# A change to a kernel

A Trainium2 kernel in raw Bass. Each change is traced through the code before it is run; then its result is given, and at the end why.

## The inputs

From the reference program:

~~~python
D_MODEL = 1024
BATCH = 1
SEQ = 512
DEPTH = 1
CTX_LEN = 256
GRID_W = 64
D_MIX = D_MODEL
RW_WIDTH = D_MIX // 2
RW_HEAD = 64
RW_HEADS = RW_WIDTH // RW_HEAD
DECAY_LORA = 64
AAA_LORA = 64
MLA_WIDTH = D_MIX - RW_WIDTH
MLA_HEADS = 8
QK_NOPE = 64
QK_ROPE = 32
QK_DIM = QK_NOPE + QK_ROPE
V_HEAD = MLA_WIDTH // MLA_HEADS
Q_LORA = 384
KV_LORA = 256
AXIS_DIM = QK_ROPE // 2
ROPE_THETA = 10000.0
Q_BLOCK = 128
NORM_EPS = 1e-6
LNX_EPS = 64e-5
ATTN_SCALE = QK_DIM ** -0.5
N_SHIFT = 3 * RW_WIDTH + 2 * DECAY_LORA + 2 * AAA_LORA
MLA_LAT = Q_LORA + KV_LORA + QK_ROPE
D_IN = N_SHIFT + RW_WIDTH + MLA_LAT + MLA_WIDTH
SPLITS = (N_SHIFT, N_SHIFT + RW_WIDTH, N_SHIFT + RW_WIDTH + MLA_LAT)
DEPTH_2 = 4
N_MIXERS = 3
HEAD_DIM = 64
MIX_WIDTH = D_MODEL
A_HEADS = 16
A_KV_HEADS = 4
A_GROUP = A_HEADS // A_KV_HEADS
A_IN = A_HEADS * HEAD_DIM + 2 * A_KV_HEADS * HEAD_DIM + MIX_WIDTH
B_HEADS = MIX_WIDTH // HEAD_DIM
WIN_H = 8
WIN_W = 16
C_HEADS = MIX_WIDTH // (2 * HEAD_DIM)
def setup_inputs(seed=0):
    out = dict(first_inputs(seed))
    for name, value in second_inputs(seed + 1).items():
        if name != "x":
            out[name + "_2"] = value
    return out
def setup_inputs(seed=0):
    import zlib
    import numpy as np
    out = dict(_drawn_inputs(seed))
    spreads = {}
    factors = {'ada_b': 3.98,
     'norm_g': 3.642,
     'rw_w2': 8.0,
     'rw_a0': 8.0,
     'rw_kk': 7.687,
     'rw_ka': 8.0,
     'rw_lnx_g': 8.0,
     'rw_lnx_b': 8.0,
     'mla_q_norm_g': 8.0,
     'mla_kv_norm_g': 8.0,
     'mla_w_uq': 4.961,
     'norm_g_2': 8.0,
     'ada_b_2': 7.901,
     'a_q_g_2': 8.0,
     'a_k_g_2': 8.0,
     'b_q_g_2': 8.0,
     'b_k_g_2': 8.0,
     'b_rpb_2': 8.0,
     'c_q_g_2': 8.0,
     'c_k_g_2': 8.0,
     'c_lam_q1_2': 64.0,
     'c_lam_k1_2': 64.0,
     'c_lam_q2_2': 7.788,
     'c_lam_k2_2': 22.007,
     'c_subln_g_2': 8.0}
    for name, (base, spread) in spreads.items():
        noise = np.random.default_rng([zlib.crc32(name.encode()), seed]).standard_normal(out[name].shape)
        drawn = base * np.exp(spread * noise) if base else spread * noise
        out[name] = jnp.asarray(drawn.astype(out[name].dtype))
    for name, factor in factors.items():
        out[name] = (out[name] * factor).astype(out[name].dtype)
    return out
~~~

## The kernel

This version passes the check below. Parts that the changes do not touch are left out, as marked.

~~~python
import math
from contextlib import ExitStack, contextmanager
import numpy as np
import concourse.bass as bass
from concourse import mybir
F32 = mybir.dt.float32
ALU = mybir.AluOpType
ACT = mybir.ActivationFunctionType
AX = mybir.AxisListType.X
P = 128
D = 1024
KT = D // P
SEQ, CTX = 512, 256
XT, CT = SEQ // P, CTX // P
NT = XT + CT
TOK = SEQ + CTX
GRID = 64
EPS = 1e-6
WCOLS = 512
RW = 512
HEAD = 64
PAIRS = RW // P
CH = 64
XC, CC = SEQ // CH, CTX // CH
# ... lines 25 to 27 left out
Q_LORA, KV_LORA, QK_ROPE, QK_NOPE = 384, 256, 32, 64
QK = QK_NOPE + QK_ROPE
MH = 8
# ... lines 31 to 45 left out
MASKS = ["up", "low", "up_i", "low_i"] + [f"up{m}" for m in LEVELS] + [f"low{m}" for m in LEVELS] + ["eye"]
# ... lines 47 to 63 left out
    inv = (10000.0 ** (-np.arange(0, axis, 2, dtype=np.float32) / np.float32(axis))).astype(np.float32)
# ... lines 65 to 83 left out
def wide(ap, axis, n):
    a = ap.unsqueeze(axis)
    shape = list(a.shape)
    shape[axis] = n
    return a.broadcast_to(shape)
SLOTS = 14
# ... lines 90 to 92 left out
    def tick(self, n=1):
        self.count += n
        return self.sem, n
    def now(self):
        return self.sem, self.count
    def at(self, n):
        return self.sem, self.base + n
class Weights:
    SLOTS = 2
# ... lines 102 to 104 left out
        self.loaded = [prog.counter(f"weights_loaded{i}") for i in range(self.SLOTS)]
# ... lines 106 to 123 left out
    def get(self, eng, again=None):
        n = self.next if again is None else again
        if again is None:
            self.next += 1
        _, rows, width = self.chunks[n]
        eng.wait_ge(self.loaded[n % self.SLOTS].sem, 16 * (n // self.SLOTS + 1))
        return self.slots[n % self.SLOTS][:, 0:rows * width].rearrange("p (k n) -> p k n", k=rows)
    def release(self, *uses):
        self.through.append(uses)
class Program:
    def __init__(self, nc, args, out, upto=None):
        self.nc, self.args, self.out, self.upto = nc, args, out, upto
# ... lines 136 to 141 left out
    def counter(self, name):
        if name not in self.counters:
            self.counters[name] = Counter(self.stack.enter_context(self.nc.semaphore(name)))
        return self.counters[name]
    def bank(self, i, n=1):
        return self.psum[:, 512 * i:512 * (i + n)]
# ... lines 148 to 152 left out
            def local(name, shape):
                return st.enter_context(self.nc.sbuf_tensor(f"{name}_{self.stages}", shape, F32))
# ... lines 155 to 161 left out
    params_loaded, x_loaded, derived, chained, eye_loaded = (pr.counter(n) for n in (
        "params_loaded", "x_loaded", "init_derived", "init_chained", "eye_loaded"))
# ... lines 164 to 167 left out
    init, lam = 0.8 - 0.6 * math.exp(-0.3 * 2), pr.lam
# ... lines 169 to 180 left out
        def _(act):
            act.wait_ge(*params_loaded.at(16))
            act.activation(pr.silu_c[:, :], pr.par[:, 0:32], ACT.Exp, scale=-1.0).then_inc(*derived.tick())
            act.wait_ge(*lam_dots.at(1))
            act.activation(lam[:, 2:4], lam[:, 0:2], ACT.Exp).then_inc(*lam_exps.tick())
        @block.gpsimd
        def _(pool):
            pool.memset(pr.ones[:, :], 1.0)
# ... lines 189 to 191 left out
            def link(ins):
                steps[0] += 1
                ins.then_inc(*chained.tick())
                dve.wait_ge(*chained.at(steps[0]))
# ... lines 196 to 218 left out
    last = {}
# ... lines 220 to 228 left out
        last[v] = done
# ... lines 230 to 236 left out
def mod_operands(pr, dve, silu_w, pick, block, step):
    dve.memset(silu_w[:, :, :], 0.0).then_inc(*step.tick())
    dve.reduce_sum(pick[:, :], pr.eye[:, :].rearrange("p (j c) -> p c j", j=4)[:, 0:2, :], AX)
    dve.wait_ge(*step.at(1))
    dve.tensor_copy(silu_w[:, :, 0:2],
                    pr.silu_c[:, 16 * block:16 * block + 16].rearrange("p (v k) -> p k v", v=2))\
        .then_inc(*step.tick())
def mod_row_sums(pe, ps, silu_w, w):
    for h in range(2):
        for j in range(4):
            k = 4 * h + j
            last = pe.matmul(ps[32 * j:32 * j + 32, :], silu_w[:, k, :], w[:, k, :],
                             start=(h == 0), stop=(h == 1))
    return last
def mod_columns(pe, ps, rows, pick):
    for f in range(4):
        last = pe.matmul(ps[:, 2 * f:2 * f + 2], rows[:, P * f:P * f + P], pick[:, :], start=True, stop=True)
    return last
# ... lines 255 to 258 left out
    multiplied, copied, turned, operands = (pr.counter(s) for s in (
        "mod_multiplied", "mod_copied", "mod_turned", "mod_operands"))
    with pr.stage() as (block, local):
        silu_w, pick = local("silu_wide", [P, KT, 32]), local("pick_rows", [P, 2])
# ... lines 263 to 290 left out
        def _(act):
            for c in range(6):
                act.wait_ge(*multiplied.at(c + 1))
                if c >= 2:
                    act.wait_ge(*turned.at(c - 1))
                act.activation(rows[:, c % 2, :], pr.bank(c % 2), ACT.Copy).then_inc(*copied.tick())
        @block.vector
        def _(dve):
            mod_operands(pr, dve, silu_w, pick, 0, operands)
            dve.wait_ge(*turned.at(6))
            dve.tensor_copy(pr.mod_sums[:, :, :], pr.bank(2)[:, 0:48].rearrange("p (f v) -> p f v", v=2))
        @block.sync
        def _(sync):
            pr.weights.send(sync)
            sync.wait_ge(*pr.counter("x_loaded").now())
def norm_stage(pr, x, tiles, out_t, bias_col, g_col):
    squared, rooted, scaled, turned, moved_a, moved_v, chained = (pr.counter(n) for n in (
        "norm_squared", "norm_rooted", "norm_scaled", "norm_turned", "norm_moved_a", "norm_moved_v", "norm_chained"))
# ... lines 309 to 311 left out
        square = local("square", [P, D])
        ss = local("sum_squares", [P, NT])
        power = local("minus_half", [P, NT])
        root = local("root", [P, NT])
# ... lines 316 to 358 left out
            def scale(i):
                dve.wait_ge(*rooted.at(i + 1))
                if i >= 2:
                    dve.wait_ge(*turned.at(i - 1))
                dve.tensor_scalar(xn[:, i % 2, :], x[:, tiles[i], :], root[:, i:i + 1], None, ALU.mult)\
                    .then_inc(*scaled.tick())
# ... lines 365 to 388 left out
        def _(sync):
            pr.weights.send(sync)
def rows_to(ap, partitions):
    return ap.partition_broadcast(partitions)
# ... lines 393 to 399 left out
    units = []
# ... lines 401 to 410 left out
     v_copied, z_gated, z_read, chained, pool_chained) = (pr.counter(s) for s in (
         "gains_loaded", "in_tables", "in_projected", "in_squared", "in_summed", "in_rooted", "in_normed",
         "in_crossed", "in_rotated", "in_turned", "in_moved", "in_v_copied", "in_z_gated", "in_z_read", "in_chained",
         "in_pool_chained"))
# ... lines 415 to 418 left out
        square = local("square", [P, 1, WCOLS])
        sums = local("sums", [P, 2, 8])
        half = local("minus_half", [P, 8])
        root = local("root", [P, 2, 8])
# ... lines 423 to 639 left out
        def _(sync):
            sync.dma_start(gains[:, 0, :], rows_to(gq[row], P)).then_inc(*g_loaded.tick(16))
            sync.dma_start(gains[:, 1, :], rows_to(gk[row], P)).then_inc(*g_loaded.tick(16))
            pr.weights.send(sync)
def pair_units(pairs):
    units, groups = [], []
# ... lines 646 to 648 left out
        groups.append(dict(dst=pair["dst"], last=len(units) - 1, z=[t["z"] for t in pair["tiles"]]))
    return units, groups
def pair_attention_stage(pr, pairs, next_mod):
    (scored, maxed, exped, filled, emptied, summed, scaled, mixed, finished, operands) = (pr.counter(s) for s in (
        "at_scored", "at_maxed", "at_exped", "at_turned", "at_moved_a", "at_chained", "at_weighted", "at_mixed",
        "at_stored", "mod_operands"))
    units, groups = pair_units(pairs)
    n = len(units)
    TURN, OUT = pr.bank(6), pr.bank(7)
    steps = range(-2, n + 1)
    mod_rows_at = {(c + 1) * n // 7: c for c in range(6 if next_mod else 0)}
    mod_cols_at = {at + 1: c for at, c in mod_rows_at.items()}
    def parts(i):
        return -(-2 * (units[i]["keys"] // P) // 4)
    fills = {}
# ... lines 664 to 673 left out
        prob = local("prob", [P, 3, 2, TOK])
        prob_t = local("prob_t", [P, 2, 12, P])
        gate_t = local("gate_t", [P, SEQ])
        neg_max = local("neg_max", [P, 4, 2])
        total = local("total", [P, 4, 2])
        inv = local("inv_total", [P, 4, 2])
# ... lines 680 to 682 left out
        def score(i, m, a=0, b=TOK):
            slot = (2 * i + m) % 3
            return pr.bank(2 * slot, 2)[:, a:b]
# ... lines 686 to 810 left out
            def do_max(i, m):
                keys = units[i]["keys"]
                dve.wait_ge(*scored.at(2 * i + m + 1))
                dve.tensor_reduce(neg_max[:, i % 4, m:m + 1], score(i, m, 0, keys), AX, ALU.max, negate=True)\
                    .then_inc(*maxed.tick())
            def do_inverse(i):
                dve.wait_ge(*exped.at(2 * i + 2))
                if i >= 4:
                    dve.wait_ge(*scaled.at(i - 3))
                dve.reciprocal(inv[:, i % 4, :], total[:, i % 4, :]).then_inc(*summed.tick())
# ... lines 821 to 832 left out
                dve.tensor_tensor(groups[group]["dst"], OUT[:, 0:width], gate_t[:, 0:width], ALU.mult)\
# ... lines 834 to 847 left out
        def _(pool):
            for i in range(n):
                pool.wait_ge(*summed.at(i + 1))
                z = units[i]["z"].rearrange("p (m f) -> p m f", m=2)
                pool.tensor_tensor(z, z, wide(inv[:, i % 4, :], 2, 64), ALU.mult).then_inc(*scaled.tick())
        @block.sync
        def _(sync):
            pr.weights.send(sync)
def attention_stage(pr, units, finish, windows=False, q_t=None, lam=None, next_mod=False):
    (scored, maxed, exped, weighted, turned, moved_a, moved_v, mixed, stored) = (pr.counter(s) for s in (
        "at_scored", "at_maxed", "at_exped", "at_weighted", "at_turned", "at_moved_a", "at_moved_v", "at_mixed",
        "at_stored"))
    table_loaded = [pr.counter("table_loaded0"), pr.counter("table_loaded1")]
    masked, window_loaded = pr.counter("table_masked"), pr.counter("window_loaded")
    slots_per_head = sum(x["head"] == 0 and x["tile"] < XT for x in units)
    odd_copied, spread_out = pr.counter("odd_copied"), pr.counter("queries_spread")
    chained, mod_step, mod_taken = pr.counter("at_chained"), pr.counter("at_mod_step"), pr.counter("mod_taken")
# ... lines 865 to 867 left out
    TURN = 2
# ... lines 869 to 873 left out
    MOD_BUFS = 1 if MOD_UNITS >= 8 else 2
# ... lines 875 to 879 left out
        prob = local("prob", [P, 3, TOK])
        prob2 = local("second_prob", [P, 2, TOK]) if maps == 2 else None
        prob_t = local("prob_t", [P, 2, NT, P])
        neg_max = local("neg_max", [P, 4, 4])
        total = local("total", [P, 4, 4])
        inv = local("inv_total", [P, 4, 2])
# ... lines 886 to 897 left out
        def score(s, a=0, b=TOK):
            return pr.bank(2 * (s % SB), 2)[:, a:b]
# ... lines 900 to 902 left out
        def out_ps(u, a, b):
            return pr.bank(5 + 2 * (u % 2))[:, 384 + a:384 + b]
# ... lines 905 to 1007 left out
            def link(ins):
                steps[0] += 1
                ins.then_inc(*chained.tick())
                dve.wait_ge(*chained.at(steps[0]))
# ... lines 1012 to 1060 left out
                    dve.scalar_tensor_tensor(units[u]["dst"], out_ps(u, 0, dv), inv[:, u % 4, 0:1],
                                             units[u]["dst"], ALU.mult, ALU.mult).then_inc(*stored.tick())
                else:
                    dve.tensor_copy(units[u]["dst"], out_ps(u, 0, dv)).then_inc(*stored.tick())
# ... lines 1065 to 1126 left out
        def _(sync):
            pr.weights.send(sync)
def layer_out_stage(pr, src, tiles, x, m_t=None):
    (turned, moved_a, moved_v, projected, gated, added) = (pr.counter(s) for s in (
        "out_turned", "out_moved_a", "out_moved_v", "out_projected", "out_gated", "out_added"))
# ... lines 1132 to 1137 left out
        gate = local("gate", [P, 2, D])
# ... lines 1139 to 1214 left out
        def _(sync):
            pr.weights.send(sync)
# ... lines 1217 to 1232 left out
def first_block(pr, upto=99):
# ... lines 1234 to 1260 left out
        layer_out_stage(pr, None, list(range(XT)), pr.X, m_t=mix_t)
    pr.rope = pr.keep("rope64", [P, 2, NT, 64])
    final_norm_stage(pr)
def shift_stage(pr, us, gate_s):
    projected, copied, shifted, chained, cleared, tanhed, gated = (pr.counter(n) for n in (
        "sh_projected", "sh_copied", "sh_shifted", "sh_chained", "sh_cleared", "sh_tanh", "sh_gated"))
# ... lines 1267 to 1338 left out
        def _(sync):
            pr.weights.send(sync)
def rwkv_load_stage(pr, masks, lora, ones, lnx):
    a = pr.args
    loaded = pr.counter("rw_loaded")
# ... lines 1344 to 1357 left out
        def _(dve):
            dve.memset(ones[:, :], 1.0)
# ... lines 1360 to 1384 left out
def rwkv_prepare_stage(pr, p, us, lora, ones, b):
    (squared, norms, rooted, spread, kk_done, lora_done, exp_done, rate_done, summed, exps, used,
     chained, act_chained, pool_chained, prods, bonus_ps, bonus_out) = (pr.counter(n) for n in (
         "pp_squared", "pp_norms", "pp_rooted", "pp_spread", "pp_kk", "pp_lora", "pp_exp", "pp_rate",
         "pp_summed", "pp_exps", "pp_used", "pp_chained", "pp_act_chained", "pp_pool_chained",
         "pp_prods", "pp_bonus", "pp_bonus_out"))
# ... lines 1391 to 1398 left out
    with pr.stage() as (block, local):
# ... lines 1400 to 1402 left out
        half = local("minus_half", [P, 2 * NT])
# ... lines 1404 to 1411 left out
        def _(act):
            act.activation(sq[:, :], k, ACT.Square, scale=kk_w).then_inc(*squared.tick())
            for d in range(2):
                if d:
                    act.wait_ge(*used.at(1))
                for j, dst in enumerate((dec, rate)):
                    bias = pr.half_w0a0[:, 8 * j + 4 * d + p:8 * j + 4 * d + p + 1]
# ... lines 1419 to 1438 left out
        def _(pool):
            pool.memset(half[:, :], -0.5).then_inc(*pool_chained.tick())
            pool.wait_ge(*pool_chained.at(1))
            pool.wait_ge(*chained.at(1))
            pool.tensor_tensor(norm[:, :], norm[:, :], half[:, :], ALU.pow).then_inc(*rooted.tick())
# ... lines 1444 to 1485 left out
            def link(ins):
                steps[0] += 1
                ins.then_inc(*chained.tick())
                dve.wait_ge(*chained.at(steps[0]))
# ... lines 1490 to 1529 left out
        def _(sync):
            sync.dma_start(resets[:, :, :], pr.args["resets"]).then_inc(*resets_loaded.tick(16))
            pr.weights.send(sync)
# ... lines 1533 to 1572 left out
        def _(dve):
            for i in v_jobs:
                job = jobs[i]
                dve.wait_ge(*multiplied.at(i + 1))
                mask = wide(masks[:, MASKS.index(job[5]), :], 1, len(job[2]))
                dve.tensor_tensor(out(job), ps(i, job), mask, ALU.mult).then_inc(*taken_v.tick())
        @block.scalar
        def _(act):
            for i in a_jobs:
                job = jobs[i]
                act.wait_ge(*multiplied.at(i + 1))
                act.activation(out(job), ps(i, job), ACT.Copy).then_inc(*taken_a.tick())
def rwkv_inverse_stage(pr, p, masks, b):
# ... lines 1586 to 1590 left out
    with pr.stage() as (block, local):
# ... lines 1592 to 1607 left out
        def _(dve):
            eye = masks[:, MASKS.index("eye"), :]
# ... lines 1610 to 1752 left out
        def _(act):
            for n in range(CC, NC):
                act.wait_ge(*y_done.at(n - CC + 1))
                for d in range(2):
                    last = act.activation(b["y"][:, d, orders[d][n], :], ps(4, d), ACT.Copy)
                last.then_inc(*y_out.tick())
def rwkv_finish_stage(pr, p, masks, lnx, b, gate_s, mix_t):
    chained, ready, rooted, squared, turned, pool_chained = (pr.counter(n) for n in (
        "rf_chained", "rf_ready", "rf_rooted", "rf_squared", "rf_turned", "rf_pool_chained"))
    with pr.stage() as (block, local):
        stat = local("stat", [P, 4, XC])
        square = local("y_square", [P, XC, HEAD])
# ... lines 1765 to 1767 left out
            def link(ins):
                steps[0] += 1
                ins.then_inc(*chained.tick())
                dve.wait_ge(*chained.at(steps[0]))
# ... lines 1772 to 1789 left out
        def _(pool):
            pool.memset(stat[:, 2, :], -0.5).then_inc(*pool_chained.tick())
            pool.wait_ge(*pool_chained.at(1))
            pool.wait_ge(*squared.at(1))
            pool.tensor_tensor(stat[:, 3, :], stat[:, 1, :], stat[:, 2, :], ALU.pow).then_inc(*rooted.tick())
# ... lines 1795 to 1803 left out
def mla_branch(pr, mix_t):
    with ExitStack() as st:
        def buf(name, shape):
            return st.enter_context(pr.nc.sbuf_tensor(name, shape, F32))
        q_t, k_t = buf("mla_q", [QK, MH, SEQ]), buf("mla_k", [QK, MH, TOK])
        v_s, z_s = buf("mla_v", [P, NT, RW]), buf("mla_z", [P, XT, RW])
# ... lines 1810 to 1825 left out
        pair_attention_stage(pr, pairs, next_mod=True)
def mla_latent_stage(pr, cq_t, ckv_t, kr, rope, z_s):
# ... lines 1828 to 1835 left out
    with pr.stage() as (block, local):
        square = local("square", [P, Q_LORA])
        ss = local("sum_squares", [P, 2, 1])
        root = local("root", [P, 2, 1])
        half = local("minus_half", [P, 1])
# ... lines 1841 to 1874 left out
        def _(act):
            def move(i):
                kind, t = units[i]
                g = PCOL["q_g"] if kind == "q" else PCOL["kv_g"]
                dst = cq_t if kind == "q" else ckv_t
# ... lines 1880 to 1922 left out
        def _(dve):
            for i in lat:
                w = width[units[i][0]]
                dve.wait_ge(*rooted.at(i + 1))
                if i >= 2:
                    dve.wait_ge(*turned.at(i - 1))
                dve.tensor_scalar(xn[:, i % 2, 0:w], pr.bank(i % 4)[:, 0:w], root[:, i % 2, :], None, ALU.mult)\
                    .then_inc(*normed.tick())
# ... lines 1931 to 1941 left out
            dve.tensor_tensor(cv[:, :, 1, :], kv[:, :, 0, :], sv[:, :, 1, :], ALU.mult).then_inc(*chained.tick())
            dve.wait_ge(*chained.at(1))
            dve.tensor_tensor(kr[:, :, :], kr[:, :, :], rope[:, 0, :, :], ALU.mult).then_inc(*chained.tick())
            dve.wait_ge(*chained.at(2))
            dve.tensor_tensor(kr[:, :, :], kr[:, :, :], cross[:, :, :], ALU.add)
        @block.sync
        def _(sync):
            sync.dma_start(rope[:, :, :, :], pr.args["rope32"]).then_inc(*rope_loaded.tick(16))
            sync.dma_start(pr.X[:, 0:XT, :], pr.args["x"].rearrange("(t p) n -> p t n", p=P))\
                .then_inc(*pr.counter("x_again").tick(16))
            pr.weights.send(sync)
            sync.wait_ge(*pr.counter("x_again").at(16))
def mla_heads_stage(pr, cq_t, ckv_t, kr, rope, q_t, k_t, v_s):
# ... lines 1955 to 1959 left out
    scale = QK ** -0.5
    with pr.stage() as (block, local):
# ... lines 1962 to 1965 left out
        def _(pe):
# ... lines 1967 to 1976 left out
            for i, (kind, t) in enumerate(units):
# ... lines 1978 to 1983 left out
                half = wn // 2
# ... lines 1985 to 1998 left out
        def _(act):
            def move(i):
                kind, t = units[i]
                act.wait_ge(*turned.at(i + 1))
                dst = q_t if kind == "q" else k_t
# ... lines 2004 to 2006 left out
            for i, (kind, t) in enumerate(units):
# ... lines 2008 to 2010 left out
                for j, ps in enumerate(views(i)):
                    hs = slice(4 * j, 4 * j + 4)
                    act.activation(rows[:, i % 2, hs, 0:QK_NOPE], ps[:, :, 0:QK_NOPE], ACT.Copy,
                                   scale=scale if kind == "q" else 1.0)
# ... lines 2015 to 2026 left out
        def _(dve):
            def move(i):
                kind, t = units[i]
                dve.wait_ge(*turned.at(i + 1))
                dst = q_t if kind == "q" else k_t
# ... lines 2032 to 2034 left out
            for i, (kind, t) in enumerate(units):
# ... lines 2036 to 2039 left out
                if kind == "q":
# ... lines 2041 to 2046 left out
                    last.then_inc(*chained.tick())
                    dve.tensor_tensor(rp, raw[:, :, :], wide(rope[:, 0, t, :], 1, MH), ALU.mult)\
                        .then_inc(*chained.tick())
                    steps += 2
                    dve.wait_ge(*chained.at(steps))
                    dve.tensor_tensor(rp, rp, cross[:, :, :], ALU.add).then_inc(*built.tick())
                else:
                    dve.tensor_copy(rp, wide(kr[:, t, :], 1, MH)).then_inc(*built.tick())
# ... lines 2055 to 2058 left out
        def _(sync):
            pr.weights.send(sync)
def final_norm_stage(pr):
    loaded, squared, rooted, chained, pool_chained = (pr.counter(n) for n in (
        "fn_loaded", "fn_squared", "fn_rooted", "fn_chained", "fn_pool_chained"))
    with pr.stage() as (block, local):
        gain = local("final_gain", [P, D])
        square = local("square", [P, D])
        ss = local("sum_squares", [P, XT])
        half = local("minus_half", [P, XT])
        root = local("root", [P, XT])
        @block.scalar
        def _(act):
            for t in range(XT):
                if t:
                    act.wait_ge(*squared.at(t))
                act.activation(square[:, :], pr.X[:, t, :], ACT.Square, accum_out=ss[:, t:t + 1])\
                    .then_inc(*squared.tick())
        @block.gpsimd
        def _(pool):
            pool.memset(half[:, :], -0.5).then_inc(*pool_chained.tick())
            pool.wait_ge(*squared.at(XT))
            pool.tensor_scalar(ss[:, :], ss[:, :], 1.0 / D, EPS, ALU.mult, ALU.add).then_inc(*pool_chained.tick())
            pool.wait_ge(*pool_chained.at(2))
            pool.tensor_tensor(root[:, :], ss[:, :], half[:, :], ALU.pow).then_inc(*rooted.tick())
        @block.vector
        def _(dve):
            dve.wait_ge(*rooted.at(1))
            dve.wait_ge(*loaded.at(48))
            for t in range(XT):
                dve.scalar_tensor_tensor(pr.X[:, t, :], pr.X[:, t, :], root[:, t:t + 1], gain[:, :],
                                         ALU.mult, ALU.mult)
        @block.sync
        def _(sync):
            sync.dma_start(gain[:, :], rows_to(pr.args["final_g"], P)).then_inc(*loaded.tick(16))
            sync.dma_start(pr.X[:, XT:NT, :], pr.args["ctx_2"].rearrange("(t p) n -> p t n", p=P))\
                .then_inc(*loaded.tick(16))
            sync.dma_start(pr.rope[:, :, :, :], pr.args["rope64"]).then_inc(*loaded.tick(16))
            pr.weights.send(sync)
def head_units(pr, kind, ctx_out, q_t, k_t, v_s, z_s):
    units = []
    for queries in [range(XT)] + ([range(XT, NT)] if ctx_out else []):
        for h, t in [(h, t) for h in range(8 if kind == "C" else 16) for t in queries]:
            qc = slice(P * t, P * t + P)
            tiles = list(range(NT)) if t < XT else list(range(XT, NT))
            kc = slice(P * tiles[0], P * (tiles[-1] + 1))
            if kind == "C":
                maps = [(q_t[64 * m:64 * m + 64, h, qc], k_t[64 * m:64 * m + 64, h, kc]) for m in range(2)]
                v = [v_s[:, k, P * h:P * h + P] for k in tiles]
                dst = z_s[:, t, P * h:P * h + P]
            else:
# ... lines 2110 to 2115 left out
                dst = z_s[:, t, 64 * h:64 * h + 64]
            units.append(dict(maps=maps, keys=P * len(tiles), v=v, dst=dst, head=h, tile=t))
    return units
def grouped_pairs(pr, ctx_out, q_t, k_t, v_s, z_s):
    pairs = []
    for queries in [range(XT)] + ([range(XT, NT)] if ctx_out else []):
        keys = range(NT) if queries[0] < XT else range(XT, NT)
        kc = slice(P * keys[0], P * (keys[-1] + 1))
        for j in range(8):
            g = j // 2
            tiles = [dict(rows=64, keys=P * len(keys),
                          q=[q_t[64 * m:64 * m + 64, j, P * t:P * t + P] for m in range(2)],
                          k=[k_t[64 * m:64 * m + 64, g, kc] for m in range(2)],
                          v=[[v_s[:, k, 64 * g:64 * g + 64] for k in keys] for m in range(2)],
                          z=z_s[:, t, P * j:P * j + P]) for t in queries]
            pairs.append(dict(tiles=tiles, dst=pr.h_t[:, j, P * queries[0]:P * (queries[-1] + 1)]))
    return pairs
def second_block(pr, upto=99):
    for i in range(4):
        if i >= upto:
            return
        kind, ctx_out = "ABCA"[i], i < 3
        bias_col, g_col = PCOL["ada_b_2"] + 24 * i, PCOL["norm_g_2"] + 8 * i
        tiles = list(range(NT))
        out_tiles = tiles if ctx_out else tiles[:XT]
        with ExitStack() as st:
            def buf(name, shape):
                return st.enter_context(pr.nc.sbuf_tensor(f"{name}_l{i}", shape, F32))
            z_s = buf("z", [P, NT, D])
            if kind == "C":
                with ExitStack() as inner:
                    def ibuf(name, shape):
                        return inner.enter_context(pr.nc.sbuf_tensor(f"{name}_l{i}", shape, F32))
                    q_t, k_t, v_s = ibuf("q", [P, KT, TOK]), ibuf("k", [P, KT, TOK]), ibuf("v", [P, NT, D])
# ... lines 2150 to 2158 stand in the diff
                        return inner.enter_context(pr.nc.sbuf_tensor(f"{name}_l{i}", shape, F32))
                    kw = KT if kind == "B" else 4
                    q_t, k_t = ibuf("q", [P, KT, TOK]), ibuf("k", [P, kw, TOK])
                    v_s = ibuf("v", [P, NT, 16, 65] if kind == "B" else [P, NT, 256])
                    norm_stage(pr, pr.X, tiles, pr.h_t, bias_col, g_col)
                    layer_in_stage(pr, i, kind, ctx_out, q_t, k_t, v_s, z_s)
                    if kind == "A":
                        pair_attention_stage(pr, grouped_pairs(pr, ctx_out, q_t, k_t, v_s, z_s), next_mod=(i < 3))
                    else:
                        units = head_units(pr, kind, ctx_out, q_t, k_t, v_s, z_s)
                        attention_stage(pr, units, "gate", windows=True, q_t=q_t, next_mod=True)
            if kind == "A":
# ... lines 2171 to 2240 stand in the diff
    a = args
    pr.X = pr.keep("x_tiles", [P, NT, D])
    pr.h_t = pr.keep("h_t", [P, KT, TOK])
    pr.par = pr.keep("params", [P, NPARAM])
    pr.eye = pr.keep("eye", [P, P])
    pr.silu_c = pr.keep("silu_c", [P, 32])
    pr.mu_self = pr.keep("mu_self", [P, SHIFT_TILES])
    pr.half_w0a0 = pr.keep("half_w0a0", [P, 16])
    pr.one_ka = pr.keep("one_ka", [P, 4])
    pr.ones = pr.keep("ones_column", [P, 2])
    pr.mod_sums = pr.keep("mod_sums", [P, 24, 2])
    pr.modulation = pr.keep("modulation", [P, 24, 2])
    pr.norm_scale = pr.keep("norm_scale", [P, 8, 2])
    pr.lam = pr.keep("lam", [P, 8])
    pr.rpb_pad = nc.dram_tensor("rpb_pad", [16 * 15 * P], F32)
    pr.weights = Weights(pr)
    if part != "second":
        first_weights(pr)
    for i in range(4):
        w, o = ((a["a_w_in_2"], a["a_w_out_2"]), (a["b_w_in_2"], a["b_w_out_2"]), (a["c_w_in_2"], a["c_w_out_2"]))[i % 3]
        for c in range(w.shape[2] // WCOLS):
            pr.weights.add(w[i // 3], WCOLS * c, WCOLS)
        if i < 3:
            for c in range(6):
                pr.weights.add(a["ada_w_2"][i + 1], WCOLS * c, WCOLS)
        for c in range(2):
            pr.weights.add(o[i // 3], WCOLS * c, WCOLS)
    init_stage(pr)
    if part != "second":
        first_block(pr, upto)
# ... lines 2271 to 2274 left out
def final_stage(pr):
    stored = pr.counter("stored")
    with pr.stage() as (block, local):
        @block.sync
        def _(sync):
            sync.dma_start(pr.out.rearrange("(t p) n -> p t n", p=P), pr.X[:, 0:XT, :]).then_inc(*stored.tick(16))
            sync.wait_ge(*stored.at(16))
# ... lines 2282 to 2294 left out
def kernel(**inputs):
# ... lines 2296 to 2305 left out
    args = {n: nc.dram_tensor(f"in_{n}_dram", a.shape, mybir.dt.from_np(a.dtype), kind="ExternalInput").ap()
# ... lines 2307 to 2311 left out
~~~

## The check

Each version is built for the chip and then run in the instruction-level simulator with its race detector on. The run must end, and the outputs must be finite and agree with the reference within bounds. A version can fail by a data race, a semaphore race, a deadlock, NaN or inf, wrong values, a read of memory that it has not written, or a refusal by the build. The simulator fills memory that was never written with NaN and refuses most reads of bytes that still belong to an earlier tile.

## Change 1, to the kernel above

~~~diff
--- before.py
+++ after.py
@@ -2150,9 +2150,7 @@
                     norm_stage(pr, pr.X, tiles, pr.h_t, bias_col, g_col)
                     layer_in_stage(pr, i, kind, ctx_out, q_t, k_t, v_s, z_s)
                     o_s = pr.h_t[:, :, :].rearrange("p k t -> p (k t)").rearrange("p (t n) -> p t n", t=NT)
-                    attention_stage(pr, head_units(pr, kind, ctx_out, q_t, k_t, v_s, o_s), "plain", lam=pr.lam[:, 4:5],
-                                    next_mod=True)
-                subnorm_stage(pr, i, o_s, z_s)
+                    diff_attention_stage(pr, i, diff_units(q_t, k_t, v_s), o_s, z_s)
             else:
                 with ExitStack() as inner:
                     def ibuf(name, shape):
@@ -2171,70 +2169,288 @@
                 layer_out_stage(pr, None, out_tiles, pr.X)
             else:
                 layer_out_stage(pr, z_s, out_tiles, pr.X)
-def subnorm_stage(pr, i, o_s, z_s):
-    a = pr.args
-    loaded, squared, summed, rooted, chained, pool_chained, gated = (pr.counter(n) for n in (
-        "sub_loaded", "sub_squared", "sub_summed", "sub_rooted", "sub_chained", "sub_pool_chained", "sub_gated"))
+def diff_units(q_t, k_t, v_s):
+    units = []
+    for queries in (range(XT, NT), range(XT)):
+        keys = range(NT) if queries[0] < XT else range(XT, NT)
+        kc = slice(P * keys[0], P * (keys[-1] + 1))
+        for t in queries:
+            for h in range(8):
+                units.append(dict(tile=t, head=h, keys=P * len(keys),
+                                  q=[q_t[64 * m:64 * m + 64, h, P * t:P * t + P] for m in range(2)],
+                                  k=[k_t[64 * m:64 * m + 64, h, kc] for m in range(2)],
+                                  v=[v_s[:, k, P * h:P * h + P] for k in keys]))
+    return units
+def diff_attention_stage(pr, layer, units, o_s, z_s):
+    (scored, maxed, exped, filled, emptied, inverted, ratioed, combined, mixed, stored, operands) = (
+        pr.counter(s) for s in (
+            "at_scored", "at_maxed", "at_exped", "at_turned", "at_moved_a", "at_chained", "at_weighted", "at_combined",
+            "at_mixed", "at_stored", "mod_operands"))
+    squared, summed, rooted, gained, normed, pool_chained, gain_loaded = (pr.counter(s) for s in (
+        "sub_squared", "sub_summed", "sub_rooted", "sub_gated", "sub_chained", "sub_pool_chained", "sub_loaded"))
+    n = len(units)
+    order = [u["tile"] for u in units if u["head"] == 0]
+    TURN, OUT = pr.bank(6), pr.bank(7)
+    steps = range(-2, n + 1)
+    mod_rows_at = {8 * c + 6: c for c in range(6)}
+    mod_cols_at = {at + 1: c for at, c in mod_rows_at.items()}
     down = 2.0 ** -40
-    init = 0.8 - 0.6 * math.exp(-0.3 * i)
+    init = 0.8 - 0.6 * math.exp(-0.3 * layer)
+    def kts(i):
+        return units[i]["keys"] // P
+    def parts(i):
+        return -(-kts(i) // 4)
+    fills = {}
+    for i in steps:
+        for g in range(parts(i) if 0 <= i < n else 0):
+            fills["probs", i, g] = len(fills) + 1
+        if i in mod_rows_at:
+            fills["mod_rows", mod_rows_at[i]] = len(fills) + 1
+        if i in mod_cols_at:
+            fills["mod_cols", mod_cols_at[i]] = len(fills) + 1
+    def half_done(i):
+        return i // 4 if 0 <= i < n and i % 4 == 3 else None
+    def summed_at(x):
+        return summed.at(4 * (x // 2) + 1 + x % 2)
     with pr.stage() as (block, local):
+        prob, prob2 = local("prob", [P, 3, TOK]), local("second_prob", [P, 2, TOK])
+        prob_t = local("prob_t", [P, 2, NT, P])
+        neg_max = local("neg_max", [P, 4, 2])
+        total = local("total", [P, 4, 2])
+        inv = local("inv_total", [P, 4, 2])
+        ratio = local("ratio", [P, 4, 2])
+        neg_lam = local("neg_lam", [P, 1])
+        mod_rows = local("mod_rows", [P, WCOLS])
+        square = mod_rows
+        silu_w, pick = local("silu_wide", [P, KT, 32]), local("pick_rows", [P, 2])
         gain = local("subln_gain", [P, P])
-        square = local("square", [P, 2, D])
-        sums = local("sums", [P, NT, 8])
-        keep = local("in_range", [P, NT, 8])
-        half = local("minus_half", [P, NT, 8])
-        root = local("root", [P, NT, 8])
-        def gate(eng, t):
-            z = z_s[:, t, :].rearrange("p (h f) -> p h f", h=8)
-            return eng.tensor_tensor(z, z, wide(gain[:, :], 1, 8), ALU.mult)
+        sums = local("sums", [P, 2, 8])
+        keep = local("in_range", [P, 2, 8])
+        half = local("minus_half", [P, 8])
+        root = local("root", [P, 2, 8])
+        def score(i, m, a=0, b=TOK):
+            slot = (2 * i + m) % 3
+            return pr.bank(2 * slot, 2)[:, a:b]
+        def out_ps(i):
+            return OUT[:, P * (i % 4):P * (i % 4) + P]
+        def by_head(x, t, a=0, b=8):
+            return x[:, t, P * a:P * b].rearrange("p (h f) -> p h f", f=P)
+        @block.tensor
+        def _(pe):
+            def do_score(i):
+                keys = units[i]["keys"]
+                for m in range(2):
+                    if 2 * i + m >= 3:
+                        pe.wait_ge(*exped.at(2 * i + m - 2))
+                for a in range(0, keys, 256):
+                    for m in range(2):
+                        last = pe.matmul(score(i, m, a, a + 256), units[i]["q"][m], units[i]["k"][m][:, a:a + 256],
+                                         start=True, stop=True)
+                        if a + 256 == keys:
+                            last.then_inc(*scored.tick())
+            def do_turn(i, g):
+                if g == 0:
+                    pe.wait_ge(*combined.at(i + 1))
+                at = fills["probs", i, g]
+                if at > 1:
+                    pe.wait_ge(*emptied.at(at - 1))
+                for kt in range(4 * g, min(4 * g + 4, kts(i))):
+                    last = pe.transpose(TURN[:, P * (kt - 4 * g):P * (kt - 4 * g) + P],
+                                        prob[:, i % 3, P * kt:P * kt + P], pr.eye[:, :])
+                last.then_inc(*filled.tick())
+            def do_mix(i):
+                if i:
+                    pe.wait_ge(*stored.at(i))
+                for kt in range(kts(i)):
+                    if kt % 4 == 0:
+                        pe.wait_ge(*emptied.at(fills["probs", i, kt // 4]))
+                    last = pe.matmul(out_ps(i), prob_t[:, i % 2, kt, :], units[i]["v"][kt],
+                                     start=(kt == 0), stop=(kt == kts(i) - 1))
+                last.then_inc(*mixed.tick())
+            for i in steps:
+                here = 0 <= i < n
+                if here:
+                    do_turn(i, 0)
+                if i + 2 < n:
+                    do_score(i + 2)
+                if here and parts(i) > 1:
+                    do_turn(i, 1)
+                if i >= 1:
+                    do_mix(i - 1)
+                if i in mod_rows_at:
+                    w = pr.weights.get(pe)
+                    at = fills["mod_rows", mod_rows_at[i]]
+                    pe.wait_ge(*emptied.at(at - 1))
+                    pe.wait_ge(*operands.at(2))
+                    mod_row_sums(pe, TURN, silu_w, w).then_inc(*filled.tick())
+                    pr.weights.release(filled.at(at))
+                if i in mod_cols_at:
+                    at = fills["mod_cols", mod_cols_at[i]]
+                    pe.wait_ge(*emptied.at(at - 1))
+                    mod_columns(pe, TURN[:, 0:8], mod_rows, pick).then_inc(*filled.tick())
         @block.scalar
         def _(act):
-            for t in range(NT):
-                if t >= 2:
-                    act.wait_ge(*summed.at(t - 1))
-                act.activation(square[:, t % 2, :], o_s[:, t, :], ACT.Square, scale=down)\
-                    .then_inc(*squared.tick())
+            def do_exp(i, m):
+                keys = units[i]["keys"]
+                act.wait_ge(*maxed.at(2 * i + m + 1))
+                if m == 0 and i >= 3:
+                    act.wait_ge(*filled.at(fills["probs", i - 3, parts(i - 3) - 1]))
+                if m == 1 and i >= 2:
+                    act.wait_ge(*combined.at(i - 1))
+                dst = prob2[:, i % 2, 0:keys] if m else prob[:, i % 3, 0:keys]
+                act.activation(dst, score(i, m, 0, keys), ACT.Exp, bias=neg_max[:, i % 4, m:m + 1],
+                               accum_out=total[:, i % 4, m:m + 1]).then_inc(*exped.tick())
+            def take_turned(i, g):
+                act.wait_ge(*filled.at(fills["probs", i, g]))
+                if i >= 2:
+                    act.wait_ge(*mixed.at(i - 1))
+                a, b = 4 * g, min(4 * g + 4, kts(i))
+                act.activation(prob_t[:, i % 2, a:b, :], TURN[:, 0:P * (b - a)].rearrange("p (x q) -> p x q", q=P),
+                               ACT.Copy).then_inc(*emptied.tick())
+            def take_out(i):
+                act.wait_ge(*mixed.at(i + 1))
+                act.activation(o_s[:, units[i]["tile"], P * units[i]["head"]:P * units[i]["head"] + P], out_ps(i),
+                               ACT.Copy, scale=inv[:, i % 4, 0:1]).then_inc(*stored.tick())
+                x = half_done(i)
+                if x is not None:
+                    act.wait_ge(*stored.at(i + 1))
+                    if x:
+                        act.wait_ge(*summed_at(x - 1))
+                    taken = [fills["mod_cols", c] for at, c in mod_cols_at.items() if at <= i]
+                    if taken:
+                        act.wait_ge(*filled.at(taken[-1]))
+                    act.activation(square[:, :], o_s[:, order[x // 2], WCOLS * (x % 2):WCOLS * (x % 2) + WCOLS],
+                                   ACT.Square, scale=down).then_inc(*squared.tick())
+            for i in steps:
+                here = 0 <= i < n
+                if 0 <= i + 1 < n:
+                    do_exp(i + 1, 1)
+                for g in range(parts(i) if here else 0):
+                    take_turned(i, g)
+                if i + 2 < n:
+                    do_exp(i + 2, 0)
+                if i >= 1:
+                    take_out(i - 1)
+                if i in mod_rows_at:
+                    if i >= 4:
+                        act.wait_ge(*summed_at(i // 4 - 1))
+                    act.wait_ge(*filled.at(fills["mod_rows", mod_rows_at[i]]))
+                    act.activation(mod_rows[:, :], TURN, ACT.Copy).then_inc(*emptied.tick())
+                if i in mod_cols_at:
+                    c = mod_cols_at[i]
+                    act.wait_ge(*filled.at(fills["mod_cols", c]))
+                    act.activation(pr.mod_sums[:, 4 * c:4 * c + 4, :],
+                                   TURN[:, 0:8].rearrange("p (f v) -> p f v", v=2), ACT.Copy)\
+                        .then_inc(*emptied.tick())
+        @block.vector
+        def _(dve):
+            def do_max(i, m):
+                keys = units[i]["keys"]
+                dve.wait_ge(*scored.at(2 * i + m + 1))
+                dve.tensor_reduce(neg_max[:, i % 4, m:m + 1], score(i, m, 0, keys), AX, ALU.max, negate=True)\
+                    .then_inc(*maxed.tick())
+            def do_inverse(i):
+                dve.wait_ge(*exped.at(2 * i + 2))
+                if i >= 4:
+                    dve.wait_ge(*stored.at(i - 3))
+                dve.reciprocal(inv[:, i % 4, :], total[:, i % 4, :]).then_inc(*inverted.tick())
+            def combine(i):
+                keys = units[i]["keys"]
+                p0, p1 = prob[:, i % 3, 0:keys], prob2[:, i % 2, 0:keys]
+                dve.wait_ge(*ratioed.at(2 * i + 2))
+                dve.scalar_tensor_tensor(p0, p1, ratio[:, i % 4, 1:2], p0, ALU.mult, ALU.add)\
+                    .then_inc(*combined.tick())
+            def sum_squares(x):
+                j, at = x // 2, 4 * (x % 2)
+                dve.wait_ge(*squared.at(x + 1))
+                if j >= 2:
+                    dve.wait_ge(*rooted.at(2 * j - 2))
+                dve.reduce_sum(sums[:, j % 2, at:at + 4], square[:, :].rearrange("p (h f) -> p h f", h=4), AX)\
+                    .then_inc(*summed.tick())
+                if at:
+                    dve.wait_ge(*summed.at(4 * j + 2))
+                    dve.tensor_scalar(keep[:, j % 2, :], sums[:, j % 2, :], 2.0 ** 48, down, ALU.is_lt, ALU.mult)\
+                        .then_inc(*summed.tick())
+                    dve.wait_ge(*summed.at(4 * j + 3))
+                    dve.tensor_scalar(sums[:, j % 2, :], sums[:, j % 2, :], 1.0 / P, EPS * down * down, ALU.mult,
+                                      ALU.add).then_inc(*summed.tick())
+            mod_operands(pr, dve, silu_w, pick, 1, operands)
+            for i in steps:
+                if i + 2 < n:
+                    do_max(i + 2, 0)
+                    do_max(i + 2, 1)
+                if 0 <= i + 1 < n:
+                    do_inverse(i + 1)
+                    combine(i + 1)
+                if half_done(i - 2) is not None:
+                    sum_squares(half_done(i - 2))
+            j = len(order) - 1
+            sum_squares(2 * j + 1)
+            dve.wait_ge(*rooted.at(2 * j + 2))
+            dve.wait_ge(*gained.at(2 * NT))
+            o, z = by_head(o_s, order[j], 0, 5), by_head(z_s, order[j], 0, 5)
+            dve.tensor_tensor(o, o, wide(root[:, j % 2, 0:5], 2, P), ALU.mult).then_inc(*combined.tick())
+            dve.wait_ge(*combined.at(n + 1))
+            dve.tensor_tensor(z, z, o, ALU.mult)
         @block.gpsimd
         def _(pool):
-            pool.memset(half[:, :, :], -0.5).then_inc(*pool_chained.tick())
-            pool.wait_ge(*loaded.at(16))
-            pool.tensor_scalar(gain[:, :], gain[:, :], 1.0 - init, None, ALU.mult).then_inc(*pool_chained.tick())
-            pool.wait_ge(*pool_chained.at(2))
-            for t in range(4):
-                gate(pool, t).then_inc(*gated.tick())
-            pool.wait_ge(*summed.at(NT + 2))
-            pool.tensor_tensor(root[:, :, :], sums[:, :, :], half[:, :, :], ALU.pow).then_inc(*rooted.tick())
-        @block.vector
-        def _(dve):
-            steps = [0]
+            steps_done = [0]
             def link(ins):
-                steps[0] += 1
-                ins.then_inc(*chained.tick())
-                dve.wait_ge(*chained.at(steps[0]))
-            for t in range(NT):
-                dve.wait_ge(*squared.at(t + 1))
-                dve.reduce_sum(sums[:, t, :], square[:, t % 2, :].rearrange("p (h f) -> p h f", h=8), AX)\
-                    .then_inc(*summed.tick())
-            dve.wait_ge(*summed.at(NT))
-            dve.tensor_scalar(keep[:, :, :], sums[:, :, :], 2.0 ** 48, down, ALU.is_lt, ALU.mult)\
-                .then_inc(*summed.tick())
-            dve.wait_ge(*summed.at(NT + 1))
-            dve.tensor_scalar(sums[:, :, :], sums[:, :, :], 1.0 / P, EPS * down * down, ALU.mult, ALU.add)\
-                .then_inc(*summed.tick())
-            dve.wait_ge(*pool_chained.at(2))
-            gate(dve, 4)
-            link(gate(dve, 5))
-            dve.wait_ge(*rooted.at(1))
-            link(dve.tensor_tensor(root[:, :, :], root[:, :, :], keep[:, :, :], ALU.mult))
-            for t in range(NT):
-                o = o_s[:, t, :].rearrange("p (h f) -> p h f", h=8)
-                link(dve.tensor_tensor(o, o, wide(root[:, t, :], 2, P), ALU.mult))
-                if t < 4:
-                    dve.wait_ge(*gated.at(t + 1))
-                dve.tensor_tensor(z_s[:, t, :], z_s[:, t, :], o_s[:, t, :], ALU.mult)
+                steps_done[0] += 1
+                ins.then_inc(*pool_chained.tick())
+                pool.wait_ge(*pool_chained.at(steps_done[0]))
+            def do_ratio(i):
+                pool.wait_ge(*inverted.at(i + 1))
+                if i >= 4:
+                    pool.wait_ge(*combined.at(i - 3))
+                pool.tensor_scalar(ratio[:, i % 4, 0:1], inv[:, i % 4, 1:2], neg_lam[:, 0:1], -1e27, ALU.mult, ALU.max)\
+                    .then_inc(*ratioed.tick())
+                pool.wait_ge(*ratioed.at(2 * i + 1))
+                pool.tensor_tensor(ratio[:, i % 4, 1:2], ratio[:, i % 4, 0:1], total[:, i % 4, 0:1], ALU.mult)\
+                    .then_inc(*ratioed.tick())
+            def gate(t, a, b):
+                z = by_head(z_s, t, a, b)
+                pool.tensor_tensor(z, z, wide(gain[:, :], 1, b - a), ALU.mult).then_inc(*gained.tick())
+            def root_of(j):
+                pool.wait_ge(*summed.at(4 * j + 4))
+                if j >= 2:
+                    pool.wait_ge(*normed.at(2 * j - 2))
+                pool.tensor_tensor(root[:, j % 2, :], sums[:, j % 2, :], half[:, :], ALU.pow).then_inc(*rooted.tick())
+                pool.wait_ge(*rooted.at(2 * j + 1))
+                pool.tensor_tensor(root[:, j % 2, :], root[:, j % 2, :], keep[:, j % 2, :], ALU.mult)\
+                    .then_inc(*rooted.tick())
+                pool.wait_ge(*rooted.at(2 * j + 2))
+            def scale(j, a, b):
+                o = by_head(o_s, order[j], a, b)
+                pool.tensor_tensor(o, o, wide(root[:, j % 2, a:b], 2, P), ALU.mult).then_inc(*normed.tick())
+            def product(j, a, b):
+                pool.wait_ge(*normed.at(2 * j + 2 if a else 2 * j + 1))
+                z, o = by_head(z_s, order[j], a, b), by_head(o_s, order[j], a, b)
+                pool.tensor_tensor(z, z, o, ALU.mult)
+            link(pool.tensor_scalar(neg_lam[:, :], pr.lam[:, 4:5], -1.0, None, ALU.mult))
+            link(pool.memset(half[:, :], -0.5))
+            pool.wait_ge(*gain_loaded.at(16))
+            link(pool.tensor_scalar(gain[:, :], gain[:, :], 1.0 - init, None, ALU.mult))
+            for i in range(n):
+                do_ratio(i)
+                if i < 2 * NT:
+                    gate(order[i // 2], 4 * (i % 2), 4 * (i % 2) + 4)
+                j, step = divmod(i - 11, 8)
+                if j >= 0 and step == 0:
+                    root_of(j)
+                if j >= 0 and step in (1, 2):
+                    scale(j, 4 * step - 4, 4 * step)
+                if j >= 0 and step in (3, 4):
+                    product(j, 4 * step - 12, 4 * step - 8)
+            j = len(order) - 1
+            root_of(j)
+            scale(j, 5, 8)
+            pool.wait_ge(*normed.at(2 * j + 1))
+            z, o = by_head(z_s, order[j], 5, 8), by_head(o_s, order[j], 5, 8)
+            pool.tensor_tensor(z, z, o, ALU.mult)
         @block.sync
         def _(sync):
-            sync.dma_start(gain[:, :], rows_to(a["c_subln_g_2"][0], P)).then_inc(*loaded.tick(16))
+            sync.dma_start(gain[:, :], rows_to(pr.args["c_subln_g_2"][0], P)).then_inc(*gain_loaded.tick(16))
             pr.weights.send(sync)
 def build(nc, args, out, part="all", upto=99):
     pr = Program(nc, args, out)
~~~

### Trace

1. The hunks, in diff order.
- The call: layer C now runs `diff_attention_stage` inside the inner stack, in place of `attention_stage` plus `subnorm_stage`.
- `diff_units`: 48 units, tiles 4, 5, 0, 1, 2, 3, eight heads each. Context units have 256 keys, the rest 768.
- Locals: prob (3 slots), second_prob (2), prob_t (2), four-slot statistics, mod_rows aliased as square.
- PE: scores in banks 0-5, TURN in bank 6, OUT in bank 7.
- ACT: exps, TURN copies, output copies, squares, mod copies.
- DVE: maxes, reciprocals, combines, square sums, the last tile's product.
- Pool: ratios, gate gain, roots, scale and product.
- Sync: the gain load. One new counter name, `at_combined`.

2. Score slots. `slot = (2 * i + m) % 3`, and PE waits `exped.at(2 * i + m - 2)`. With s=2i+m, the slot's last user is s-3, whose exp is number s-2. s=3 waits 1, s=50 waits 48, s=95 waits 93. ACT issues exps as (0,0), (0,1), (1,0), so the count follows s. Each exp waits for its own max, so DVE and ACT never read one slot together, and PE overwrites only after both. The two maps use different row tiles but separate bank pairs. A 256-column piece stays in one bank. Closed.

3. Prob buffers. prob[i%3] is rewritten after `filled` of the last part of i-3; i=3 uses part 0, since context `parts` is 1. prob2[i%2] waits `combined.at(i - 1)`, which is combine(i-2). prob_t[i%2] waits `mixed.at(i - 1)`, mix(i-2). All three name the latest reader.

4. Statistics with four slots. Can exp(i+4,0) overwrite `total` while Pool still reads it for ratio(i)? It waits for the transpose of i+1, which waited `combined.at(i+2)`, which waited `ratioed.at(2i+4)`; ratio(i) ended earlier. `inv` waits `stored.at(i - 3)`, after take_out(i-4), itself behind combine(i-4) and therefore ratio(i-4). `ratio` waits `combined.at(i - 3)`. `neg_max` for i+4 follows its score, which follows exp(i,m). Closed for each.

5. Fill numbering. Both PE and ACT go through a step as probs parts, then mod_rows, then mod_cols, as `fills` does. Steps 6, 14, ..., 46 have rows and 7, ..., 47 have columns: six weight chunks. The columns matmul waits `emptied.at(at - 1)`, later than the mod_rows copy on the same in-order ACT queue. TURN is therefore never written while read.

6. OUT. Four 128-column regions share bank 7, and every new mix starts with start=True. The Trainium skill's PSUM page says that first matmul clears written-bits over the whole bank in its quadrants, and that two engines in one bank and quadrant collide. `if i: pe.wait_ge(*stored.at(i))` means mix(i) starts after take_out(i-1) finished, so no group is open and no ACT read is running.

7. The aliased buffer. Does a square overwrite mod_rows before the columns matmul reads it, or the reverse? For c=0: the square of x=0 is issued at ACT step 4. mod_rows is written at step 6 after `summed_at(0)`=1. Columns are filled at step 7. The square of x=1 (unit 7, step 8) has taken=[c 0] because 7<=7, and waits for that fill. For c=5: x=10 at step 44, rows at 46 wait `summed_at(10)`=21, columns at 47, x=11 at step 48 waits the last fill. Square against square waits `summed_at(x - 1)`. Every handoff has its wait.

8. Norm sums. Each tile gives 1+3 summed ticks: even x is 4j+1, odd x 4j+2, keep 4j+3, affine 4j+4. `summed_at` matches. `keep` is computed before the affine overwrites sums, behind a wait. Reusing sums at j>=2 waits `rooted.at(2j-2)`, after both Pool reads of j-2. Root slot reuse waits `normed.at(2j-2)`: last j=5 needs 8, reached with j=3.

9. Pool tail. `divmod(i - 11, 8)`: i=11 gives root_of(0), i=14, 15 its products, i=43 to 47 cover j=4. Tile j=5 is outside the loop. DVE's loop ends at i=48, half_done(46) None, and x=11 is handled explicitly. normed reaches 10, then 11 after the three-head scale, the value awaited. DVE takes heads 0-4, Pool 5-7: disjoint. DVE waits gained=12, all twelve gates, and its own combined=49.

10. Does product on Pool see its gated z? Gates run at i=0..11, products from 14. Between them Pool waits on its own later ratioed ticks. The page on GPSIMD in the Trainium skill says each core starts the next instruction as soon as it finishes its share, and that a read of partitions a different core wrote can be stale; here the waits on later Pool completions order product after the gates. Closed.

11. Deadlock. Around unit 8j+11: Pool's root_of(j) needs sum_squares(2j+1) at DVE step 8j+9, which needs the square from ACT step 8j+8, which needs mix(8j+7) at PE step 8j+8. DVE step 8j+9 first needs ratio(8j+10), which Pool issues before unit 8j+11. PE step i needs combine(i) from DVE step i-1, and that needs exp(i,1) at the start of ACT step i-1, whose max is from DVE step i-2. Each dependence points to an earlier item. The first steps, -2 and -1, run score 0, max 0, exp (0,0), then score 1, without waiting forward.

12. Values. ratio is -lam*inv1*total0, and the output copy scales by inv0, giving p0/total0 - lam*p1/total1. The clamp at -1e27 times at most 768 stays finite. Where it acts, the square sum exceeds `2.0 ** 48` and keep makes the root zero, as the removed stage did. The lines forming lam are left out; a large negative lam would meet no upper clamp.

13. Space. Six 24576-byte tensors (x, h_t, z, q, k, v) are 147456. Two weight slots of 8x512 words, a shape inferred from the chunks, add 32768, and rope 3072. Locals: 9216+6144+6144+2048+1024+512, plus 364 for the small ones and pick, 25452. The sum is 208748 against about 212,800. Eye 512 and the small kept tensors near 760 leave about 2800 for params, whose width is left out. Padding may cost some; no overflow is shown.

14. Legality and names. Pool touches only SBUF; mixed pointer and immediate scalars are fp32. o_s is h_t viewed as 6x1024=6144 elements, equal to 8x768. Weight releases remain six, each on its fill. Each counter is incremented by one engine.

15. Weighing. No fault follows from the printed lines. The riskiest access is the square written into mod_rows, closed by `act.wait_ge(*filled.at(taken[-1]))` and the `summed_at` wait before the rows copy. Remaining doubt lies in the tight space and the unseen range of lam. The forecast is a pass.

Verdict before the run: it passes the check (chance of passing: 82 in 100).

### Result

The version passed the check. It also gave the right result on a Trainium2 chip.

## Why change 1 passed

A near version deadlocked:

~~~text
DeadlockException: Deadlock detected!
simulate(): machine quiescent with 15 timeline(s) still parked — deadlock:
  Core 0: DVE waits for PE, PE waits for ACT, ACT waits for DVE.
  Core 0: DVE is stuck at I-25493 (TensorReduce, kernel.py:2350): at_scored (Sem197) is 270 and must be >= 271. PE I-23841 (Matmult, kernel.py:2247) would add 1, but comes 9 instructions after I-23831, where PE is stuck; 113 more instructions would add to it.
  Core 0: PE is stuck at I-23831 (Matmult, kernel.py:2258): at_moved_a (Sem201) is 330 and must be >= 331. ACT I-24855 (Activation, kernel.py:2338) would add 1, but comes 1 instruction after I-24854, where ACT is stuck; 165 more instructions would add to it.
[cut]
~~~

From that version to this one:

~~~diff
--- before.py
+++ after.py
@@ -2193,5 +2193,5 @@
     TURN, OUT = pr.bank(6), pr.bank(7)
     steps = range(-2, n + 1)
-    mod_rows_at = {(c + 1) * n // 7: c for c in range(6)}
+    mod_rows_at = {8 * c + 6: c for c in range(6)}
     mod_cols_at = {at + 1: c for at, c in mod_rows_at.items()}
     down = 2.0 ** -40
~~~

The easiest place to break was liveness around the buffer shared by `square` and `mod_rows`. Before copying modulation rows, ACT runs `act.wait_ge(*summed_at(i // 4 - 1))`. With `{8 * c + 6: c for c in range(6)}` that asks for x=2c. Its square is issued at ACT step 8c+4 and its sum at DVE step 8c+5. That DVE step first needs `do_max(8c+7)`, whose score PE issues at step 8c+5, before the row fill at 8c+6. The wait can always be met.

The near version put rows at 6, 13, 20, 27, 34 and 41. At 20, ACT waits for x=4, squared in that same ACT step and summed at DVE step 21. DVE step 21 first takes the max of unit 23. Its score follows `do_turn(21, 0)` on PE, and that waits `emptied.at(at - 1)`, the row copy ACT has not issued.

The message shows this cycle: DVE on at_scored, PE on at_moved_a, ACT on DVE. Its "113 more" fits: after score 47 of 96, 49 remain here and 64 in the last layer. The code decides: ACT may not wait on a DVE item that needs a PE item behind ACT's own next copy.

The trace in hindsight. The forecast was right. Step 7 came nearest: it lists both handoffs of the shared buffer and the values 1 and 21, but treats them only as data order. Step 11 concludes "Each dependence points to an earlier item" without running the chain from the row copy through `summed_at` to DVE, PE and back to ACT. That holds here, yet the listed chains would read the same for the near version, which deadlocked. Step 12's claim about sums above `2.0 ** 48` was not derived, step 13 left the width of params open, and step 14's six earlier releases rest on left-out lines. The result settles that the space fits and that the values hold for the tested inputs; behaviour for other values of lam is not run.

To carry over. When a buffer is shared between a pipelined stage and work inserted at chosen steps, place each cross-engine wait in the step schedule and check, for every insertion step, that the awaited item does not need something queued behind the waiting instruction.
